# A change to a kernel

A Trainium2 kernel in Tile. Each change is traced through the code before it is run; then its result is given, and at the end why.

## The inputs

From the reference program:

~~~python
D_MODEL = 1024
BATCH = 1
SEQ = 1024
DEPTH = 1
CONV_WIDTH = D_MODEL // 2
CONV_KERNEL = 31
N_HEADS = 8
HEAD_DIM = 64
ATT_WIDTH = N_HEADS * HEAD_DIM
N_BRANCH = 2
D_FF = -(-8 * D_MODEL // (3 * 256)) * 256
IN_COLS = 2 * CONV_WIDTH + 3 * ATT_WIDTH + N_BRANCH * D_MODEL
Q_BLOCK = 128
EPS = 1e-6
kernel_name = "hybrid_conformer_stickbreaking_block"
_drawn_inputs = setup_inputs
def setup_inputs(seed: int = 0) -> dict:
    key = jax.random.key(seed)
    ks = jax.random.split(key, 20)
    D = D_MODEL
    return {
        "x": _normal(ks[0], (BATCH, SEQ, D), 1.0),
        "c": _normal(ks[1], (BATCH, D), 1.0),
        "ada_w": _normal(ks[2], (DEPTH, D, 6 * D), D ** -0.5),
        "ada_b": _normal(ks[3], (DEPTH, 6 * D), 0.02),
        "pre_mix_g": 1.0 + _normal(ks[4], (DEPTH, D), 0.02),
        "post_mix_g": 1.0 + _normal(ks[5], (DEPTH, D), 0.02),
        "pre_ffn_g": 1.0 + _normal(ks[6], (DEPTH, D), 0.02),
        "post_ffn_g": 1.0 + _normal(ks[7], (DEPTH, D), 0.02),
        "w_in": _normal(ks[8], (DEPTH, D, IN_COLS), D ** -0.5),
        "conv_w": _normal(ks[9], (DEPTH, CONV_KERNEL, CONV_WIDTH), CONV_KERNEL ** -0.5),
        "conv_b": _normal(ks[10], (DEPTH, CONV_WIDTH), 0.02),
        "conv_ln_g": 1.0 + _normal(ks[11], (DEPTH, CONV_WIDTH), 0.02),
        "conv_ln_b": _normal(ks[12], (DEPTH, CONV_WIDTH), 0.02),
        "w_conv_out": _normal(ks[13], (DEPTH, CONV_WIDTH, D), CONV_WIDTH ** -0.5),
        "w_att_out": _normal(ks[14], (DEPTH, ATT_WIDTH, D), ATT_WIDTH ** -0.5),
        "w_o": _normal(ks[15], (DEPTH, D, D), D ** -0.5),
        "w_ffn_in": _normal(ks[16], (DEPTH, D, 2 * D_FF), D ** -0.5),
        "w_ffn_out": _normal(ks[17], (DEPTH, D_FF, D), D_FF ** -0.5),
    }
def setup_inputs(seed=0):
    import zlib
    import numpy as np
    out = dict(_drawn_inputs(seed))
    spreads = {}
    factors = {'pre_mix_g': 4.644,
     'post_mix_g': 4.761,
     'pre_ffn_g': 4.712,
     'post_ffn_g': 23.298,
     'conv_b': 6.61,
     'conv_ln_g': 25.892,
     'conv_ln_b': 26.178}
    for name, (base, spread) in spreads.items():
        noise = np.random.default_rng([zlib.crc32(name.encode()), seed]).standard_normal(out[name].shape)
        drawn = base * np.exp(spread * noise) if base else spread * noise
        out[name] = __import__('jax').numpy.asarray(drawn.astype(out[name].dtype))
    for name, factor in factors.items():
        out[name] = (out[name] * factor).astype(out[name].dtype)
    return out
~~~

## The kernel

This version passes the check below. Parts that the changes do not touch are left out, as marked.

~~~python
from collections import deque
from contextlib import ExitStack
from itertools import count
import concourse.bass as bass
import concourse.tile as tile
from concourse import mybir
from concourse._compat import with_exitstack
from concourse.masks import make_identity
F32 = mybir.dt.float32
F32R = mybir.dt.float32r
BF16 = mybir.dt.bfloat16
AF = mybir.ActivationFunctionType
# ... lines 13 to 15 left out
P = 128
D = 1024
T = 1024
KT = D // P
CH = 512
NCH = T // CH
HD = 64
# ... lines 23 to 30 left out
FT = 22
# ... lines 32 to 47 left out
EARLY = 9
# ... lines 49 to 51 left out
NH = KT // 2
# ... lines 53 to 68 left out
def tile_block(ctx: ExitStack, tc: tile.TileContext, xT, vecs, crow, ada1, ada2, win, wv, wcv, wat, wo, w1, w2, cvw, out):
    nc = tc.nc
    act, dve, pool, pe = nc.scalar, nc.vector, nc.gpsimd, nc.tensor
    def mkpool(stack, name, bufs=1, **kw):
        return stack.enter_context(tc.tile_pool(name=name, bufs=bufs, reuse_waits="tile", **kw))
    small = mkpool(ctx, "small")
    wp = mkpool(ctx, "wp", 3)
    hp = mkpool(ctx, "hp", 16)
    dp = ctx.enter_context(tc.tile_pool(name="dp", bufs=1, space=DRAM))
# ... lines 78 to 89 left out
    def load(dst, src):
        nc.sync.dma_start(dst, src)
    def store(dst, src):
        nc.gpsimd.dma_start(dst, src)
# ... lines 94 to 100 left out
    ones = small.tile([P, P], F32, name="ones")
# ... lines 102 to 108 left out
    eps = small.tile([P, 1], F32, name="eps")
    pool.memset(eps, EPS)
    mod = small.tile([P, 48], F32, name="mod")
    scale1 = small.tile([P, KT], F32, name="scale1")
    scale2 = small.tile([P, KT], F32, name="scale2")
# ... lines 114 to 129 left out
        act.activation(dst, ps_sum, AF.Abs_reciprocal_sqrt, bias=eps, scale=1.0 / n)
        act.activation(m, ps_sum, AF.Identity, bias=eps, scale=1.0 / n)
# ... lines 132 to 134 left out
    def copy_to(eng, dst, src):
        if eng is act:
            act.activation(dst, src, AF.Copy)
        else:
            eng.tensor_copy(dst, src)
    def load_w(src, name, hi_eng=act, lo_eng=dve):
        raw = wp.tile([P, T], F32, tag="wraw", name=f"{name}_raw")
        load(raw, src)
        hi = wp.tile([P, T], F32R, tag="whi", name=f"{name}_hi")
        lo = wp.tile([P, T], F32R, tag="wlo", name=f"{name}_lo")
        copy_to(hi_eng, hi, raw)
        lo_eng.tensor_tensor(lo, raw, hi, op=ALU.subtract)
        return hi, lo
    def gemm(banks, w, a, kts, woff=0):
        (whi, wlo), (ahi, alo) = w, a
        kl = list(kts)
        n = len(kl)
        for i, k in enumerate(kl):
            cols = slice(woff + i * P, woff + (i + 1) * P)
# ... lines 154 to 169 left out
    with ExitStack() as s0:
# ... lines 171 to 173 left out
            return p0.tile([P, T], F32, tag="sq", name=name, bufs=2)
        cb = sgp.tile([P, D], F32, name="cb", bufs=1)
        aws, xs, w0s = {}, [], []
# ... lines 177 to 187 left out
        rstd = p0.tile([P, T], F32, name="rstd0")
# ... lines 189 to 194 left out
        with tc.high_priority(offset=SOONER):
# ... lines 196 to 200 left out
            for k in range(KT):
                if k == 0:
                    act.activation(rstd, xs[k], AF.Square)
                else:
                    sq = sq_tile0(f"sq{k}")
# ... lines 206 to 221 left out
        def gemm_k(banks, w, k):
            cols = slice(k * P, (k + 1) * P)
# ... lines 224 to 227 left out
        for k in range(KT):
            with tc.high_priority(offset=SOONER):
                shift, scale = mod[:, k:k + 1], scale1[:, k:k + 1]
# ... lines 231 to 233 left out
                else:
# ... lines 235 to 237 left out
                    act.activation(shift, psh[:, k:k + 1], AF.Identity, bias=vec[:, C_ADAB + k:C_ADAB + k + 1],
                                   scale=1.0)
# ... lines 240 to 244 left out
                hi, lo = (hp.tile([P, T], F32R, tag="act", name=f"{nm}{k}") for nm in ("hhi", "hlo"))
# ... lines 246 to 257 left out
    HK = KT // 2
    GP = dve
# ... lines 260 to 262 left out
    def w_op(name, src, hi_eng, lo_eng):
        t = wp.tile([P, 2, CH], F32R, tag=("whi", "wlo")[next(uid) % 2], name=name)
        copy_to(hi_eng, t[:, 0], src)
        lo_eng.tensor_tensor(t[:, 1], src, t[:, 0], op=ALU.subtract)
        return t[:, 0], t[:, 1]
    def prod0(bank_, w, b, first=True):
        for j in range(HK):
            cols = slice(j * P, (j + 1) * P)
# ... lines 271 to 279 left out
    with ExitStack() as sC:
        pc = mkpool(sC, "pc")
        with ExitStack() as sA:
# ... lines 283 to 305 left out
            def conv(ct):
# ... lines 307 to 310 left out
                for hf in range(2):
                    cv = bank(f"pcv{ct}_{hf}")
                    o = sgp.tile([P, NG // 2, TM], F32, tag="sg", name=f"co{ct}_{hf}", bufs=2)
                    for gi in range(NG // 2):
                        g = hf * (NG // 2) + gi
                        for d in range(SH):
                            n, at = divmod((g * SH + d) * P, T)
                            if n == len(wts):
                                wts.append(wp.tile([P, T], F32, tag="wraw", name=f"cvw{ct}_{n}"))
# ... lines 320 to 322 left out
                    for gi in range(NG // 2):
                        b = C_CB + ct * NG + hf * (NG // 2) + gi
                        act.activation(o[:, gi], cv[:, gi * TM:(gi + 1) * TM], AF.Identity, bias=vec[:, b:b + 1],
                                       scale=1.0)
                    load(u_d[ct][hf * (NG // 2):(hf + 1) * (NG // 2)].rearrange("g p m -> p g m"), o)
            def v_half(hf):
                w = [load_w(wv[hf, g], f"wv{hf}_{g}", act, pool if hf else dve) for g in range(2)]
                tiles = []
                for tb in range(KT):
# ... lines 332 to 335 left out
                    for k in range(KT):
                        whi, wlo = w[k // 4]
# ... lines 338 to 347 left out
            def qk_pair(p):
# ... lines 349 to 351 left out
                A, B = slice(0, HD), slice(HD, P)
# ... lines 353 to 378 left out
            def head(p, hh, qst, kst, klo, vts, oT):
# ... lines 380 to 385 left out
                for ci, c in enumerate(order):
# ... lines 387 to 391 left out
                    for sc in range(nsc - 1, -1, -1):
                        probs = []
                        for i in (2 * c, 2 * c + 1):
                            W = P * (i + 1)
# ... lines 396 to 419 left out
                        for jp in range(min(c, 2 * sc + 1), 2 * sc - 1, -1):
# ... lines 421 to 432 left out
                            for jj in range(2):
                                j = 2 * jp + jj
                                lhs = vts[j][:, hidx].rearrange("p a d -> p (a d)")
                                cols = slice(jj * 256, jj * 256 + 256)
# ... lines 437 to 471 left out
            for i in GPAIRS:
                raw = wp.tile([P, T], F32, tag="wraw", name=f"ew{i}")
                load(raw, win[20 + 2 * i])
                e = [sgp.tile([P, CH], F32, tag="sg", name=f"ee{q}_{i}", bufs=2) for q in range(2)]
                k1 = bank(f"k1_{i}")
# ... lines 477 to 485 left out
    with ExitStack() as sG:
# ... lines 487 to 492 left out
        def st(name):
# ... lines 494 to 506 left out
        for j in range(HK):
# ... lines 508 to 510 left out
            b11, b12, b21, b22 = f[0][:, :CH], f[0][:, CH:], f[1][:, :CH], f[1][:, CH:]
# ... lines 512 to 518 left out
        def pair_load(i):
            wg = wp.tile([P, T], F32, tag="wraw", name=f"gw{i}a")
            load(wg, win[20 + 2 * i])
            wu = wp.tile([P, T], F32, tag="wraw", name=f"gw{i}b")
            load(wu, win[21 + 2 * i])
            pairs[i] = wg, wu
            p1s[i] = xt(f"ga{i}")
            load(p1s[i], e_d0[i])
        def sig_out(t, n, c):
            act.activation(t, t, AF.Sigmoid, bias=0.0, scale=1.0)
            store(s_d[n][:, c * CH:(c + 1) * CH], t)
        def other_five(i):
            wg, wu = pairs[i]
            p1 = p1s[i]
            a11, a12, a21, a22 = wg[:, :CH], wg[:, CH:], wu[:, :CH], wu[:, CH:]
            s1, s2, s3 = (st(f"g{nm}_{i}") for nm in ("s1", "s2", "s3"))
            v, w_, c21 = xt(f"gv_{i}"), xt(f"gw_{i}"), xt(f"gc_{i}")
            dve.tensor_tensor(s1, a21, a22, op=ALU.add)
            dve.tensor_tensor(s2, s1, a11, op=ALU.subtract)
            s2o = w_op(f"s2o_{i}", s2, act, GP)
            dve.tensor_tensor(s3, a11, a21, op=ALU.subtract)
            s4 = s2
            dve.tensor_tensor(s4, a12, s2, op=ALU.subtract)
            ka, kc = bkg(f"ka_{i}"), bkg(f"kc_{i}")
            prod0(ka, s2o, "T2")
            dve.tensor_tensor(v, ka, p1, op=ALU.add)
            prod0(kc, w_op(f"s1o_{i}", s1, act, GP), "T1")
            dve.tensor_tensor(w_, kc, p1, op=ALU.add)
            prod0(ka, w_op(f"s3o_{i}", s3, act, GP), "T3", False)
            dve.tensor_tensor(w_, ka, w_, op=ALU.add)
            sig_out(w_, 2 * i + 1, 1)
            prod0(kc, w_op(f"s4o_{i}", s4, act, dve), "B22", False)
            dve.tensor_tensor(v, kc, v, op=ALU.add)
            sig_out(v, 2 * i, 1)
            prod0(ka, w_op(f"a22_{i}", a22, act, dve), "T4", False)
            dve.tensor_tensor(c21, ka, p1, op=ALU.add)
            sig_out(c21, 2 * i + 1, 0)
        cacc, chi, clo, yc, wcs = [], [], [], [], {}
        def split_r(src, names, hi_eng, lo_eng):
            hi, lo = (hp.tile([P, T], F32R, tag="act", name=nm) for nm in names)
            copy_to(hi_eng, hi, src)
            lo_eng.tensor_tensor(lo, src, hi, op=ALU.subtract)
            return hi, lo
        def ln_all():
            for ct in range(CONVT):
                t = hp.tile([P, T], F32, tag="act", name=f"cr{ct}")
                load(t, channels(u_d[ct]))
                cacc.append(t)
            for c in range(NCH):
                cs = slice(c * CH, (c + 1) * CH)
                la, lm, ls = (hp.tile([P, 2, CH], F32, tag="act", name=f"l{nm}{c}") for nm in "ams")
                s0_, s1_, mean = la[:, 0], la[:, 1], lm[:, 0]
# ... lines 571 to 575 left out
                pe.matmul(pm, ones, s0_, start=True, stop=True)
                act.activation(mean, pm, AF.Copy, bias=0.0, scale=1.0 / 512)
                for ct in range(CONVT):
                    dve.tensor_tensor(cacc[ct][:, cs], cacc[ct][:, cs], mean, op=ALU.subtract)
                    if ct == 0:
                        act.activation(s1_, cacc[ct][:, cs], AF.Square)
                    else:
                        act.activation(ls[:, ct % 2], cacc[ct][:, cs], AF.Square)
                        (dve if c in LN_DVE1 else pool).tensor_tensor(s1_, s1_, ls[:, ct % 2], op=ALU.add)
                pvv = psg.tile([P, CH], F32, tag="ln", name=f"lnv{c}", bufs=1)
                pe.matmul(pvv, ones, s1_, start=True, stop=True)
                rstd_from(s0_, lm[:, 1], s1_, pvv, 512)
                for ct in range(CONVT):
                    dve.tensor_tensor(cacc[ct][:, cs], cacc[ct][:, cs], s0_, op=ALU.mult)
            for ct in range(CONVT):
# ... lines 591 to 593 left out
                act.activation(sg, a, AF.Sigmoid, bias=b_, scale=g)
                act.activation(a, a, AF.Identity, bias=b_, scale=g)
                o = hp.tile([P, T], F32, tag="act", name=f"csil{ct}")
                ar, sr = (t.rearrange("p (r m) -> p r m", r=PH) for t in (a, sg))
                (pool if ct in SILU_POOL else dve).tensor_tensor(
                    o.rearrange("p (m r) -> p r m", r=PH), ar, sr, op=ALU.mult)
                cacc[ct] = o
        a2 = deque(range(2 * KT, 4 * KT))
        def ada2_dots(ins, n):
            for _ in range(n):
                col = a2.popleft()
                w = pg.tile([P, D], F32, tag="f", name=f"ada2_{col}", bufs=2)
                load(w, ada2[col - 2 * KT])
                with tc.issue_after(ins.ins):
                    dot_c(w, cb, col)
        def y_conv(n):
            if n % 2 == 0:
                wcs[n // 2] = load_w(wcv[n // 2], f"wc{n}", act, dve)
            y = flat(ot(f"yc{n}"))
            load(y, s_d[n])
            yb = {c: bkg(f"pyc{n}_{c}") for c in range(NCH)}
            gemm(yb, wcs[n // 2], (chi, clo), range(4), woff=(n % 2) * CH)
            for c in range(NCH):
                cs = slice(c * CH, (c + 1) * CH)
                last = dve.tensor_tensor(y[:, cs], yb[c], y[:, cs], op=ALU.mult)
            yc.append(y)
            return last
        pair_load(GPAIRS[0])
        for q, i in enumerate(GPAIRS):
# ... lines 623 to 628 left out
        for ct in range(CONVT):
            hi, lo = split_r(cacc[ct], (f"chi{ct}", f"clo{ct}"), act, dve)
            chi.append(hi)
            clo.append(lo)
# ... lines 633 to 635 left out
        for p in range(4):
            of = wp.tile([P, T], F32, tag="wraw", name=f"of{p}")
            load(of, o_d[p])
            hi, lo = (flat(ot(f"{nm}{p}", F32R)) for nm in ("ohi", "olo"))
            copy_to(act, hi, of)
            dve.tensor_tensor(lo, of, hi, op=ALU.subtract)
            ohi.append(hi)
            olo.append(lo)
        wa = None
        for n in range(KT):
            if n % 2 == 0:
                wa = load_w(wat[n // 2], f"wa{n}", act, dve)
            sg = [xt(f"sga{n}_{c}") for c in range(NCH)]
            yb = {c: bkg(f"pya{n}_{c}") for c in range(NCH)}
            gemm(yb, wa, (ohi, olo), range(4), woff=(n % 2) * CH)
            y = yc[n]
            for c in range(NCH):
                cs = slice(c * CH, (c + 1) * CH)
                load(sg[c], s_d[8 + n][:, cs])
                last = dve.tensor_tensor(sg[c], yb[c], sg[c], op=ALU.mult)
                dve.tensor_tensor(y[:, cs], y[:, cs], sg[c], op=ALU.add)
            hi, lo = split_r(y, (f"mhi{n}", f"mlo{n}"), act, dve)
            mhi.append(hi)
            mlo.append(lo)
        assert not a2
        add_bias(16, 32)
        fold_gate(gpost1, 16, C_POST1)
        load(cb_d, cb)
    sS.close()
    sM.close()
    po_ = mkpool(ctx, "ops")
    nops = [0]
    def op_tile(name):
        nops[0] += 1
        if nops[0] <= 12:
            return po_.tile([P, 2, CH], F32R, tag="op", name=name, bufs=12)
        return hp.tile([P, 2, CH], F32R, tag="act", name=name)
    def make_op(name, src, hi_eng, lo_eng):
        t = op_tile(name)
        copy_to(hi_eng, t[:, 0], src)
        lo_eng.tensor_tensor(t[:, 1], src, t[:, 0], op=ALU.subtract)
        return t
    HK = KT // 2
    B = {}
    e_d = [dp.tile([P, 2, CH], F32, name=f"e_d{f}") for f in range(EARLY)]
    PINNED = tuple(getattr(mybir.EngineType, e) for e in ("PE", "DVE", "Activation"))
    def pin(start):
        last = {}
        for i in nc.cur_bb.bb.instructions[start:]:
            if i.engine not in PINNED:
                continue
            if i.engine in last:
                tc.add_manual_dep(i, last[i.engine].name,
                                  mybir.DependencyInfo(mybir.DependencyClass.NoSync, mybir.DependencyReason.SCHED_ONLY))
            last[i.engine] = i
    with ExitStack() as sF:
        pv = mkpool(sF, "pv")
        psd = mkpool(sF, "psd", 8, space=PSUM)
        def y2(name, dt=F32):
            return pv.tile([P, 2, CH], dt, tag="y2", name=name, bufs=8)
        def flat2(t):
            return t.rearrange("p a b -> p (a b)")
        def wtmp(name):
# ... lines 699 to 705 stand in the diff
            return r
        def wo_part(bank_, w, c, k0, k1):
            cs = slice(c * CH, (c + 1) * CH)
            for k in range(k0, k1):
                cols = slice(k * P, (k + 1) * P)
# ... lines 711 to 717 stand in the diff
            h2[n, c] = y
            act.activation(y, bank_, AF.Identity, bias=0.0, scale=gpost1[:, n:n + 1])
            if c not in ysum:
# ... lines 721 to 729 stand in the diff
            return ps_sum
        xrt = {}
        def xr_load(c):
            for n in range(0, KT, 2):
                xrt[c, n // 2] = t = po_.tile([P, 2, CH], F32, tag="op", name=f"xr{c}_{n}", bufs=12)
                for q in range(2):
                    load(t[:, q], xT[n + q][:, c * CH:(c + 1) * CH])
        def res_mul(c, n, r):
            dve.tensor_tensor(h2[n, c], h2[n, c], r, op=ALU.mult)
        def res_add(c, n):
            y, xr = h2[n, c], xrt[c, n // 2][:, n % 2]
# ... lines 741 to 757 stand in the diff
        for n in range(KT):
            yb = dbank(f"pwo0_{n}")
            w = load_w(wo[n], f"wo0_{n}", act, dve)
            wo_part(yb, w, 0, 0, KT)
            pairs_w[n] = w
            if n == HK:
                xr_load(0)
            if n < KT - 1:
                last = evac(0, n, yb)
                for col in ((), (32, 33), (34, 35), (36, 37), (38,), (39,), ())[n]:
                    w = flat2(y2(f"ada2_{col}"))
                    load(w, ada2[col - 2 * KT])
                    with tc.issue_after(last.ins):
# ... lines 771 to 983 stand in the diff
            lo_eng.tensor_tensor(t[:, 1], src, t[:, 0], op=ALU.subtract)
            return t[:, 0], t[:, 1]
        def prod(bank_, w, b, first=True):
            hi, lo = w
            for j in range(HK):
                cols = slice(j * P, (j + 1) * P)
                t = B[b, j]
                for s, (st, mv) in enumerate(((hi, 0), (hi, 1), (lo, 0))):
                    pe.matmul(bank_, st[:, cols], t[:, mv], start=(first and j == 0 and s == 0),
                              stop=(j == HK - 1 and s == 2), skip_group_check=not first)
        def w2_forms(j):
            a11, a12, a21, a22 = (wtmp(f"w2r{q}_{j}") for q in range(4))
            for q, t in enumerate((a11, a12, a21, a22)):
                load(t, w2[j][:, q])
            def put(i, src):
                t = y2(f"w2o_{j}_{i}", F32R)
                copy_to(act, t[:, 0], src)
                dve.tensor_tensor(t[:, 1], src, t[:, 0], op=ALU.subtract)
                store(w_d[j][:, i], t.bitcast(F32))
            dve.tensor_tensor(a22, a21, a22, op=ALU.add)
            put(W_S1, a22)
            dve.tensor_tensor(a21, a11, a21, op=ALU.subtract)
            put(W_S3, a21)
            dve.tensor_tensor(a11, a22, a11, op=ALU.subtract)
# ... lines 1008 to 1016 stand in the diff
            early = f < EARLY
            ka, kc = bk("ka"), bk("kc")
            p1s = y2(f"p1_{f}")
            p1, sil0 = p1s[:, 0], p1s[:, 1]
            uw = y2(f"uw_{f}")
            u2, w_ = uw[:, 0], uw[:, 1]
            if early:
                load(p1s, e_d[f])
            else:
                prod(ka, w_op(f"a11_{f}", a11, act, dve), "B11")
                act.activation(p1, ka, AF.Copy)
                kb = bk("kb")
                prod(kb, w_op(f"a12_{f}", a12, act, dve), "B21")
                dve.tensor_tensor(sil0, kb, p1, op=ALU.add)
            act.activation(sil0, sil0, AF.Silu, bias=0.0, scale=1.0)
            def take(dst, src):
                if early:
# ... lines 1034 to 1067 stand in the diff
    with ExitStack() as sG:
        pg = mkpool(sG, "pg")
        psg = mkpool(sG, "psg", 4, space=PSUM)
        def g_tile(name):
            return po_.tile([P, 2, CH], F32, tag="op", name=name, bufs=12)
        def h_tile(name, dt=F32):
            return hp.tile([P, 2, CH], dt, tag="act", name=name)
        def x_tile(name):
            return pg.tile([P, 2, CH], F32, tag="xr", name=name, bufs=4)
        def bank(name):
            return psg.tile([P, CH], F32, tag="main", name=name)
        def op2(name, src, hi_eng, lo_eng, t=None):
            if t is None:
                t = pg.tile([P, 2, CH], F32R, tag="gt", name=name, bufs=GT)
            copy_to(hi_eng, t[:, 0], src)
            lo_eng.tensor_tensor(t[:, 1], src, t[:, 0], op=ALU.subtract)
            return t[:, 0], t[:, 1]
        def wop2(name, src, hi_eng, lo_eng):
            t = wp.tile([P, 2, CH], F32R, tag=("whi", "wlo")[next(uid) % 2], name=name)
            copy_to(hi_eng, t[:, 0], src)
            lo_eng.tensor_tensor(t[:, 1], src, t[:, 0], op=ALU.subtract)
            return t[:, 0], t[:, 1]
        ka = [psg.tile([P, CH], F32, tag="ka", name=f"ka_{n}") for n in range(NH)]
        def mm(dst, w, g, n, first, last, more=False):
            cols = slice(n * P, (n + 1) * P)
            for s, (st, mv) in enumerate(((0, 0), (0, 1), (1, 0))):
                pe.matmul(dst, w[st][:, cols], g[mv], start=first and s == 0, stop=last and s == 2,
                          skip_group_check=more)
        ahead = deque()
        def pull(n):
            while todo and len(ahead) < n:
                fn, j = todo.popleft()
                ahead.append(fn(j))
        def gate_dots(n):
            cbt = wp.tile([P, D], F32, tag="wraw", name=f"cb_{n}")
            load(cbt, cb_d)
            for q in range(2):
                w = wp.tile([P, D], F32, tag="wraw", name=f"ada2_{40 + n + q}")
                load(w, ada2[24 + n + q])
                dot_c(w, cbt, 40 + n + q)
        def sweep(name, prep, first, kc=None):
            bks = [ka, kc or [bank(f"{name}_{n}") for n in range(NH)]]
            kept = []
            for j in range(FH):
                pull(1 + AHEAD)
                ops = prep(j, ahead.popleft())
# ... lines 1114 to 1119 left out
                else:
                    kept.append(ops)
            pull(AHEAD)
            for i in range(2):
                for n in range(NH):
                    for jj, ops in enumerate(kept):
                        mm(bks[i][n], *ops[i], n, False, jj == LASTJ - 1, not first[i])
            return bks[1]
        def add(eng, o, a, b):
            eng.tensor_tensor(o, a, b, op=ALU.add)
        def sub(eng, o, a, b):
            eng.tensor_tensor(o, a, b, op=ALU.subtract)
        X = [g_tile(f"X{j}") for j in range(FH)]
        Y = [h_tile(f"Y{j}") for j in range(FH)]
        T4 = []
        def w_ready(j, i):
            t = wp.tile([P, 2, CH], F32R, tag=("whi", "wlo")[next(uid) % 2], name=f"w2f{i}_{j}")
            load(t.bitcast(F32), w_d[j][:, i])
            return t[:, 0], t[:, 1]
        def load1(j):
            x = X[j]
            w = wp.tile([P, 2, CH], F32, tag="wraw", name=f"wa_{j}")
            load(w, w2[j][:, :2])
            load(x, g_d[j][:, :, 0])
# ... lines 1144 to 1148 left out
        def load2(j):
            x, y = X[j], Y[j]
            ws = w_ready(j, W_S2), w_ready(j, W_S1)
            load(y, g_d[j][:, :, 1])
# ... lines 1153 to 1165 left out
        def prep3(j, ws):
            x, y = X[j], Y[j]
            r = [(ws[0], op2(f"gt3_{j}", y[:, 0], act, dve)), (ws[1], op2(f"gb22_{j}", y[:, 1], act, dve))]
            with tc.high_priority(offset=-LATER):
                T4.append(op2(f"gt4_{j}", x[:, 1], act, dve, h_tile(f"gt4_{j}", F32R)))
            return r
        def load4(j):
            w = wp.tile([P, 2, CH], F32, tag="wraw", name=f"wd_{j}")
            load(w[:, 0], w2[j][:, 3])
# ... lines 1175 to 1185 left out
        def sum_sq(name, ys):
            acc = pg.tile([P, CH], F32, tag="acc", name=name, bufs=2)
            for n, y in enumerate(ys):
                if n == 0:
                    act.activation(acc, y, AF.Square)
                else:
                    sq = sq_tile(f"{name}_{n}")
                    act.activation(sq, y, AF.Square)
                    add(dve, acc, acc, sq)
            return acc
        def finish(c, h, ps_sum, yy, last=None):
            n = ps_sum.shape[-1]
            cols = slice(h * n, (h + 1) * n)
            dcols = slice(c * CH + h * n, c * CH + (h + 1) * n)
            rs = pg.tile([P, CH], F32, tag="rs", name=f"frs{c}{h}", bufs=2)[:, :n]
            m, a = (sq_tile(f"frs{c}{h}{i}")[:, :n] for i in "ma")
            rstd_from(rs, m, a, ps_sum, D)
            for m in range(4):
                xr = xrs[c, m]
                y = ytile[yy[m // 2], m % 2]
                for i in range(2):
                    yi = y[:, i, cols]
                    if c == 0 and m < 2:
                        dve.tensor_tensor(yi, yi, rs, op=ALU.mult)
                    else:
                        src = last[2 * (m - 2) + i][:, cols] if last else yi
                        dve.scalar_tensor_tensor(yi, src, gpost2[:, 2 * m + i:2 * m + i + 1], rs, op0=ALU.mult,
                                                 op1=ALU.mult)
                    add(dve, yi, yi, xr[:, i, cols])
                load(out[2 * m:2 * m + 2, :, dcols].rearrange("n p t -> p n t"), y[:, :, cols])
        xrs = {}
        def load_x1(c, alloc):
            for m in range(4):
                t = alloc(f"xr{c}_{m}")
                for i in range(2):
                    load(t[:, i], x1_d[2 * m + i][:, c * CH:(c + 1) * CH])
# ... lines 1222 to 1227 left out
        for n in range(NH):
            act.activation(c11[n], ka[n], AF.Copy)
        for n in range(NH):
            add(dve, c11[n], b2[n], c11[n])
        with tc.high_priority(offset=-LATER):
            acc0 = sum_sq("acc0", c11)
            for m in range(2):
                load(c11_d[:, 2 * m:2 * m + 2], ytile["c11", m])
        kc = sweep("pb", prep2, (False, True))
        for n in range(NH):
            act.activation(c12[n], ka[n], AF.Copy)
        for n in range(NH):
            act.activation(c22[n], kc[n], AF.Copy)
        add_bias(40, 48)
        fold_gate(gpost2, 40, C_POST2)
        sweep("pc", prep3, (False, False), kc)
# ... lines 1244 to 1247 left out
        W = CH // 2
# ... lines 1249 to 1270 left out
        for h in range(2):
            cols = slice(h * W, (h + 1) * W)
# ... lines 1273 to 1278 left out
            for n in range(NH):
                sq = sq_tile(f"fsq{h}_{n}")[:, :W]
# ... lines 1281 to 1295 left out
def kernel(**inputs):
# ... lines 1297 to 1332 left out
        "wo": _tiles(a["w_o"][0]),
        "w1": _tiles(a["w_ffn_in"][0]),
# ... lines 1335 to 1339 left out
    for name, arr in host.items():
        arr = np.ascontiguousarray(arr)
        arrays[f"in_{name}_dram"] = arr
        args.append(nc.dram_tensor(f"in_{name}_dram", arr.shape, mybir.dt.from_np(arr.dtype), kind="ExternalInput").ap())
    args.append(nc.dram_tensor("out_0_dram", (KT, P, T), F32, kind="ExternalOutput").ap())
# ... lines 1345 to 1349 left out
~~~

## The check

Each version is built for the chip and then run in the instruction-level simulator with its race detector on. The run must end, and the outputs must be finite and agree with the reference within bounds. A version can fail by a data race, a semaphore race, a deadlock, NaN or inf, wrong values, a read of memory that it has not written, or a refusal by the build. The simulator fills memory that was never written with NaN and refuses most reads of bytes that still belong to an earlier tile. Tile gives a tile its slot at its first write; tiles of one tag take their slots in the order in which the code first writes them, while other ready work may be reordered; a deadlock over slots is found when the kernel is built.

## Change 1, to the kernel above

~~~diff
--- before.py
+++ after.py
@@ -699,7 +699,7 @@
             return pv.tile([P, CH], F32, tag="wt", name=name, bufs=9)
         def dbank(name):
             return psd.tile([P, CH], F32, tag="main", name=name)
-        h2, ysum, ynext = {}, {}, {}
+        h2, ysum, ysq, ynext = {}, {}, {}, {}
         def rstd(name, ps_sum):
             r, m, a = (wtmp(f"{name}{i}") for i in ("r", "m", "a"))
             rstd_from(r, m, a, ps_sum, D)
@@ -711,7 +711,7 @@
                 for q, (st, mv) in enumerate(((w[0], mhi), (w[0], mlo), (w[1], mhi))):
                     pe.matmul(bank_, st[:, cols], mv[k][:, cs], start=(k == 0 and q == 0),
                               stop=(k == KT - 1 and q == 2))
-        def evac(c, n, bank_):
+        def evac_a(c, n, bank_):
             if (n % HK, c) not in ynext:
                 ynext[n % HK, c] = y2(f"y{c}_{n % HK}")
             y = ynext[n % HK, c][:, n // HK]
@@ -721,9 +721,14 @@
                 ysum[c] = wtmp(f"ysum{c}")
                 act.activation(ysum[c], bank_, AF.Square)
             else:
-                sq = wtmp(f"ysq{c}_{n}")
-                act.activation(sq, bank_, AF.Square)
-                return dve.tensor_tensor(ysum[c], ysum[c], sq, op=ALU.add)
+                ysq[c, n] = wtmp(f"ysq{c}_{n}")
+                act.activation(ysq[c, n], bank_, AF.Square)
+        def evac_d(c, n):
+            if (c, n) in ysq:
+                return dve.tensor_tensor(ysum[c], ysum[c], ysq[c, n], op=ALU.add)
+        def evac(c, n, bank_):
+            evac_a(c, n, bank_)
+            return evac_d(c, n)
         def total(name, src):
             ps_sum = dbank(name)
             pe.matmul(ps_sum, ones, src, start=True, stop=True)
@@ -741,17 +746,6 @@
             dve.tensor_tensor(y, y, xr, op=ALU.add)
             store(x1_d[n][:, c * CH:(c + 1) * CH], y)
             act.activation(xr, y, AF.Square)
-        def res(c, r, ns):
-            ns = list(ns)
-            res_mul(c, ns[0], r)
-            for n, m in zip(ns, ns[1:] + [None]):
-                if m is not None:
-                    res_mul(c, m, r)
-                res_add(c, n)
-        def scaled(c, n, r):
-            y = h2[n, c]
-            dve.tensor_tensor(y, y, r, op=ALU.mult)
-            act.activation(y, y, AF.Identity, bias=mod[:, 24 + n:25 + n], scale=scale2[:, n:n + 1])
         pairs_w = {}
         cb2 = flat2(y2("cb2"))
         load(cb2, cb_d)
@@ -771,213 +765,6 @@
                         dot_c(w, cb2, col)
         add_bias(32, 40)
         fold_scale(scale2, 32, C_PRE2)
-        begin = len(nc.cur_bb.bb.instructions)
-        WORDER = (5, 6, 7, 4, 3, 2, 1, 0)
-        wes = {}
-        def early_w(f):
-            wes[f] = load_w(w1[f], f"we{f}", act, dve)
-        yb1 = {}
-        def step(k, k0=0, k1=KT):
-            n = WORDER[k]
-            if k0 == 0:
-                yb1[k] = dbank(f"pwo1_{n}")
-            wo_part(yb1[k], pairs_w[n], 1, k0, k1)
-        def step_w(k):
-            n = WORDER[k]
-            pairs_w[n] = load_w(wo[n], f"wo1_{n}", act, dve)
-        def step_out(k):
-            evac(1, WORDER[k], yb1[k])
-        evac(0, KT - 1, yb)
-        step(0, 0, 4)
-        psq = total("psq0", ysum[0])
-        step(0, 4)
-        r = rstd("yrs0", psq)
-        res(0, r, (0, 1, 2))
-        step(1)
-        step_out(0)
-        step_w(3)
-        res(0, r, (3, 4, 5))
-        step(2)
-        step_out(1)
-        res(0, r, (6, 7))
-        step_w(4)
-        xsum = wtmp("xsum0")
-        def xs(n):
-            return xrt[0, n // 2][:, n % 2]
-        dve.tensor_tensor(xsum, xs(0), xs(1), op=ALU.add)
-        dve.tensor_tensor(xsum, xsum, xs(2), op=ALU.add)
-        step(3)
-        step_out(2)
-        for n in range(3, KT):
-            dve.tensor_tensor(xsum, xsum, xs(n), op=ALU.add)
-        step_w(5)
-        step(4, 0, 6)
-        psx = total("psx0", xsum)
-        step(4, 6)
-        step_out(3)
-        step_w(6)
-        xr_load(1)
-        r = rstd("xrs0", psx)
-        scaled(0, 0, r)
-        scaled(0, 1, r)
-        scaled(0, 2, r)
-        step(5)
-        step_out(4)
-        step_w(7)
-        for n in range(3, KT):
-            scaled(0, n, r)
-        B_AT = {n: op_tile(f"b{n}_0") for n in range(KT)}
-        def make_b(n, eng):
-            t, y = B_AT[n], h2[n, 0]
-            copy_to(eng, t[:, 0], y)
-            dve.tensor_tensor(t[:, 1], y, t[:, 0], op=ALU.subtract)
-            B[("B11" if n < HK else "B21"), n % HK] = t
-        for n in range(4):
-            make_b(n, dve)
-        step(6)
-        step_out(5)
-        early_w(0)
-        for n in range(4, 6):
-            make_b(n, act)
-        step(7)
-        step_out(6)
-        early_w(1)
-        for n in range(6, KT):
-            make_b(n, act)
-        es, kbs = {}, {}
-        def ke(f, i):
-            bn = ("B11", "B21")[i]
-            kb = kbs[f, i] = dbank(f"ke{f}_{i}")
-            wf = wes[f]
-            for j in range(HK):
-                cols = slice(i * CH + j * P, i * CH + (j + 1) * P)
-                t = B[bn, j]
-                for q, (st, mv) in enumerate(((0, 0), (0, 1), (1, 0))):
-                    pe.matmul(kb, wf[st][:, cols], t[:, mv], start=(j == 0 and q == 0),
-                              stop=(j == HK - 1 and q == 2))
-        def e_first(f):
-            es[f] = wtmp(f"e0_{f}")
-            act.activation(es[f], kbs[f, 0], AF.Copy)
-            store(e_d[f][:, 0], es[f])
-        def e_second(f):
-            e1 = wtmp(f"e1_{f}")
-            dve.tensor_tensor(e1, kbs[f, 1], es[f], op=ALU.add)
-            store(e_d[f][:, 1], e1)
-        def t2_sub(j):
-            b11, b12, b22 = h2[j, 0], h2[j, 1], h2[HK + j, 1]
-            dve.tensor_tensor(b11, b12, b11, op=ALU.subtract)
-            t2 = t2s[j] = wtmp(f"t2_{j}")
-            dve.tensor_tensor(t2, b22, b11, op=ALU.subtract)
-        def operand(b, j, src):
-            t = op_tile(f"{b}_{j}o")
-            act.activation(t[:, 0], src, AF.Copy)
-            B[b, j] = t
-            return lambda: dve.tensor_tensor(t[:, 1], src, t[:, 0], op=ALU.subtract)
-        t2s = {}
-        ke(0, 0)
-        step_out(7)
-        early_w(2)
-        psq = total("psq1", ysum[1])
-        ke(0, 1)
-        e_first(0)
-        r = rstd("yrs1", psq)
-        res(1, r, (0, 1, 2, 3))
-        ke(1, 0)
-        ke(1, 1)
-        e_first(1)
-        res(1, r, (4, 5, 6, 7))
-        ke(2, 0)
-        ke(2, 1)
-        e_first(2)
-        psx = dbank("psx1")
-        def px(n):
-            pe.matmul(psx, ones, xrt[1, n // 2][:, n % 2], start=(n == 0), stop=(n == KT - 1))
-        for n in range(4):
-            px(n)
-        early_w(3)
-        e_second(0)
-        ke(3, 0)
-        for n in range(4, KT):
-            px(n)
-        early_w(4)
-        e_second(1)
-        ke(3, 1)
-        r = rstd("xrs1", psx)
-        scaled(1, 0, r)
-        scaled(1, 4, r)
-        scaled(1, 1, r)
-        scaled(1, 5, r)
-        e_first(3)
-        early_w(5)
-        ke(4, 0)
-        ke(4, 1)
-        e_first(4)
-        scaled(1, 2, r)
-        scaled(1, 6, r)
-        t2_sub(0)
-        scaled(1, 3, r)
-        scaled(1, 7, r)
-        t2_sub(1)
-        los = [operand("T2", 0, t2s[0])]
-        e_second(2)
-        e_second(3)
-        t2_sub(2)
-        los.append(operand("T2", 1, t2s[1]))
-        t2_sub(3)
-        for j in (2, 3):
-            los.append(operand("T2", j, t2s[j]))
-        early_w(6)
-        ke(5, 0)
-        ke(5, 1)
-        e_first(5)
-        for lo in los:
-            lo()
-        e_second(4)
-        los = [operand("T1", j, h2[j, 0]) for j in range(HK)]
-        early_w(7)
-        ke(6, 0)
-        ke(6, 1)
-        e_first(6)
-        for lo in los:
-            lo()
-        for j in range(HK):
-            b21, b12, b22 = h2[HK + j, 0], h2[j, 1], h2[HK + j, 1]
-            dve.tensor_tensor(b12, b22, b12, op=ALU.subtract)
-            dve.tensor_tensor(b21, b21, t2s[j], op=ALU.subtract)
-        e_second(5)
-        early_w(8)
-        los = [operand("T3", j, h2[j, 1]) for j in range(HK)]
-        ke(7, 0)
-        ke(7, 1)
-        e_first(7)
-        raws = {}
-        def raw_w(f):
-            wg = wp.tile([P, T], F32, tag="wraw", name=f"w1g{f}")
-            load(wg, w1[f])
-            wu = wp.tile([P, T], F32, tag="wraw", name=f"w1u{f}")
-            load(wu, w1[FT + f])
-            raws[f] = wg[:, :CH], wg[:, CH:], wu[:, :CH], wu[:, CH:]
-        raw_w(0)
-        a11, a12, a21, a22 = raws[0]
-        s1, s2 = wtmp("s1_0"), wtmp("s2_0")
-        dve.tensor_tensor(s1, a21, a22, op=ALU.add)
-        dve.tensor_tensor(s2, s1, a11, op=ALU.subtract)
-        sums0 = s1, s2
-        for lo in los:
-            lo()
-        e_second(6)
-        los = [operand("T4", j, h2[HK + j, 0]) for j in range(HK)]
-        for lo in los:
-            lo()
-        ke(8, 0)
-        ke(8, 1)
-        e_first(8)
-        los = [operand("B22", j, h2[HK + j, 1]) for j in range(HK)]
-        for lo in los:
-            lo()
-        e_second(7)
-        e_second(8)
-        pin(begin)
         def w_op(name, src, hi_eng, lo_eng):
             t = wp.tile([P, 2, CH], F32R, tag=("whi", "wlo")[next(uid) % 2], name=name)
             copy_to(hi_eng, t[:, 0], src)
@@ -1008,9 +795,301 @@
             put(W_S2, a11)
             dve.tensor_tensor(a12, a12, a11, op=ALU.subtract)
             put(W_S4, a12)
-        for f in range(FT):
-            if f:
-                raw_w(f)
+        dsh = small.tile([P, HK], F32, name="dsh")
+        dve.tensor_tensor(dsh, mod[:, 24 + HK:24 + KT], mod[:, 24:24 + HK], op=ALU.subtract)
+        begin = len(nc.cur_bb.bb.instructions)
+        WORDER = (5, 6, 7, 4, 3, 2, 1, 0)
+        raws, wes, yb1, kbs, es, T2 = {}, {}, {}, {}, {}, {}
+        B_AT = {n: op_tile(f"b{n}_0") for n in range(KT)}
+        def wl(key, src):
+            raws[key] = wp.tile([P, T], F32, tag="wraw", name=f"w_{key}_raw")
+            load(raws[key], src)
+        def wh(key):
+            hi = wp.tile([P, T], F32R, tag="whi", name=f"w_{key}_hi")
+            copy_to(act, hi, raws[key])
+            wes[key] = hi
+        def wlo(key):
+            lo = wp.tile([P, T], F32R, tag="wlo", name=f"w_{key}_lo")
+            dve.tensor_tensor(lo, raws[key], wes[key], op=ALU.subtract)
+            wes[key] = wes[key], lo
+        def W(k):
+            return f"o{k}"
+        def S(k, k0=0, k1=KT):
+            if k0 == 0:
+                yb1[k] = dbank(f"pwo1_{k}")
+            wo_part(yb1[k], pairs_w[WORDER[k]] if k < 3 else wes[W(k)], 1, k0, k1)
+        def ya(k):
+            evac_a(1, WORDER[k], yb1[k])
+        def yd(k):
+            evac_d(1, WORDER[k])
+        def root(name, ps):
+            r, m, a = (wtmp(f"{name}{i}") for i in "rma")
+            act.activation(r, ps, AF.Abs_reciprocal_sqrt, bias=eps, scale=1.0 / D)
+            act.activation(m, ps, AF.Identity, bias=eps, scale=1.0 / D)
+            def rest():
+                dve.tensor_tensor(a, r, r, op=ALU.mult)
+                dve.scalar_tensor_tensor(a, m, -0.5, a, op0=ALU.mult, op1=ALU.mult)
+                dve.scalar_tensor_tensor(r, a, 1.5, r, op0=ALU.add, op1=ALU.mult)
+                return r
+            return rest
+        def xs(c, n):
+            return xrt[c, n // 2][:, n % 2]
+        def xadd(c, acc, *ns):
+            for n in ns:
+                dve.tensor_tensor(acc, acc, xs(c, n), op=ALU.add)
+        def norm(c, n, r):
+            y = h2[n, c]
+            dve.scalar_tensor_tensor(y, y, scale2[:, n:n + 1], r, op0=ALU.mult, op1=ALU.mult)
+        def shift(n):
+            return mod[:, 24 + n:25 + n]
+        def bh(t, n, c):
+            act.activation(t[:, 0], h2[n, c], AF.Identity, bias=shift(n), scale=1.0)
+        def bl(t, n, c):
+            dve.scalar_tensor_tensor(t[:, 1], h2[n, c], shift(n), t[:, 0], op0=ALU.add, op1=ALU.subtract)
+        def b0h(*ns):
+            for n in ns:
+                bh(B_AT[n], n, 0)
+                B[("B11" if n < HK else "B21"), n % HK] = B_AT[n]
+        def b0l(*ns):
+            for n in ns:
+                bl(B_AT[n], n, 0)
+        def ke(f, i):
+            if i == 0:
+                kbs[f] = dbank(f"ke{f}")
+            for j in range(HK):
+                cols = slice(i * CH + j * P, i * CH + (j + 1) * P)
+                t = B[("B11", "B21")[i], j]
+                for q, (st, mv) in enumerate(((0, 0), (0, 1), (1, 0))):
+                    pe.matmul(kbs[f], wes[f][st][:, cols], t[:, mv], start=(i == 0 and j == 0 and q == 0),
+                              stop=(j == HK - 1 and q == 2), skip_group_check=i > 0)
+        def e(f, i):
+            t = wtmp(f"e{i}_{f}")
+            act.activation(t, kbs[f], AF.Copy)
+            store(e_d[f][:, i], t)
+        def hi_of(b, j, src):
+            B[b, j] = t = op_tile(f"{b}_{j}o")
+            act.activation(t[:, 0], src, AF.Copy)
+        def lo_of(b, j, src):
+            t = B[b, j]
+            dve.tensor_tensor(t[:, 1], src, t[:, 0], op=ALU.subtract)
+        def t12(j):
+            b11, b12, b22 = h2[j, 0], h2[j, 1], h2[HK + j, 1]
+            dve.tensor_tensor(b11, b12, b11, op=ALU.subtract)
+            T2[j] = wtmp(f"t2_{j}")
+            dve.scalar_tensor_tensor(T2[j], b22, shift(HK + j), b11, op0=ALU.add, op1=ALU.subtract)
+            hi_of("T2", j, T2[j])
+        def t3(j):
+            b12, b22 = h2[j, 1], h2[HK + j, 1]
+            dve.scalar_tensor_tensor(b12, b22, dsh[:, j:j + 1], b12, op0=ALU.add, op1=ALU.subtract)
+            hi_of("T3", j, b12)
+        def t4(j):
+            b21 = h2[HK + j, 0]
+            dve.scalar_tensor_tensor(b21, b21, shift(HK + j), T2[j], op0=ALU.add, op1=ALU.subtract)
+            hi_of("T4", j, b21)
+        def b22h(j):
+            B["B22", j] = t = op_tile(f"B22_{j}o")
+            bh(t, HK + j, 1)
+        def b22l(j):
+            bl(B["B22", j], HK + j, 1)
+        for k in (3, 4, 5):
+            wl(W(k), wo[WORDER[k]])
+        evac_a(0, KT - 1, yb)
+        evac_d(0, KT - 1)
+        S(0, 0, 4)
+        psq = total("psq0", ysum[0])
+        S(0, 4)
+        fin = root("yrs0", psq)
+        ya(0)
+        wh(W(3))
+        r = fin()
+        def m(n):
+            dve.tensor_tensor(h2[n, 0], h2[n, 0], r, op=ALU.mult)
+        def a(n):
+            res_add(0, n)
+        m(0)
+        m(1)
+        a(0)
+        m(2)
+        a(1)
+        wlo(W(3))
+        wl(W(6), wo[WORDER[6]])
+        m(3)
+        a(2)
+        S(1)
+        ya(1)
+        wh(W(4))
+        m(4)
+        a(3)
+        wlo(W(4))
+        wl(W(7), wo[WORDER[7]])
+        xsum = wtmp("xsum0")
+        dve.tensor_tensor(xsum, xs(0, 0), xs(0, 1), op=ALU.add)
+        m(5)
+        a(4)
+        m(6)
+        xadd(0, xsum, 2)
+        a(5)
+        yd(1)
+        S(2)
+        ya(2)
+        wh(W(5))
+        xadd(0, xsum, 3, 4)
+        m(7)
+        a(6)
+        a(7)
+        wlo(W(5))
+        wl(0, w1[0])
+        xadd(0, xsum, 5, 6, 7)
+        S(3)
+        ya(3)
+        wh(W(6))
+        S(4, 0, 6)
+        psx = total("psx0", xsum)
+        S(4, 6)
+        fin = root("xrs0", psx)
+        xr_load(1)
+        wlo(W(6))
+        wl(1, w1[1])
+        yd(2)
+        yd(3)
+        r = fin()
+        wh(W(7))
+        for n in range(4):
+            norm(0, n, r)
+            b0h(n)
+        wlo(W(7))
+        wl(2, w1[2])
+        S(5)
+        ya(4)
+        wh(0)
+        norm(0, 4, r)
+        norm(0, 5, r)
+        b0l(0, 1)
+        norm(0, 6, r)
+        norm(0, 7, r)
+        b0h(4, 5, 6, 7)
+        b0l(2, 3)
+        wlo(0)
+        wl(3, w1[3])
+        S(6)
+        ya(5)
+        yd(4)
+        yd(5)
+        b0l(4, 5, 6, 7)
+        ya(6)
+        wh(1)
+        yd(6)
+        S(7)
+        ke(0, 0)
+        ya(7)
+        wlo(1)
+        wl(4, w1[4])
+        yd(7)
+        e(0, 0)
+        psq = total("psq1", ysum[1])
+        ke(1, 0)
+        fin = root("yrs1", psq)
+        wh(2)
+        wlo(2)
+        wl(5, w1[5])
+        ke(0, 1)
+        e(1, 0)
+        e(0, 1)
+        r = fin()
+        def m(n):
+            dve.tensor_tensor(h2[n, 1], h2[n, 1], r, op=ALU.mult)
+        def a(n):
+            res_add(1, n)
+        ke(1, 1)
+        m(0)
+        m(4)
+        a(0)
+        m(1)
+        a(4)
+        m(5)
+        a(1)
+        wh(3)
+        e(1, 1)
+        wlo(3)
+        wl(6, w1[6])
+        ke(2, 0)
+        m(2)
+        a(5)
+        m(6)
+        a(2)
+        e(2, 0)
+        m(3)
+        a(6)
+        m(7)
+        a(3)
+        a(7)
+        xsum = wtmp("xsum1")
+        dve.tensor_tensor(xsum, xs(1, 0), xs(1, 4), op=ALU.add)
+        xadd(1, xsum, 1, 5, 2, 6)
+        ke(3, 0)
+        e(3, 0)
+        psx = dbank("psx1")
+        for i, t in enumerate((xsum, xs(1, 3), xs(1, 7))):
+            pe.matmul(psx, ones, t, start=i == 0, stop=i == 2)
+        wh(4)
+        wlo(4)
+        wl(7, w1[7])
+        ke(2, 1)
+        fin = root("xrs1", psx)
+        e(2, 1)
+        ke(3, 1)
+        wh(5)
+        e(3, 1)
+        ke(4, 0)
+        e(4, 0)
+        r = fin()
+        norm(1, 0, r)
+        norm(1, 4, r)
+        t12(0)
+        norm(1, 1, r)
+        norm(1, 5, r)
+        wlo(5)
+        wl(8, w1[8])
+        t12(1)
+        ke(5, 0)
+        ke(4, 1)
+        e(5, 0)
+        e(4, 1)
+        norm(1, 2, r)
+        norm(1, 6, r)
+        t12(2)
+        wh(6)
+        wlo(6)
+        norm(1, 3, r)
+        norm(1, 7, r)
+        t12(3)
+        ke(5, 1)
+        e(5, 1)
+        wh(7)
+        for j in range(HK):
+            lo_of("T2", j, T2[j])
+        wlo(7)
+        ke(6, 0)
+        e(6, 0)
+        ke(7, 0)
+        e(7, 0)
+        for j in range(HK):
+            hi_of("T1", j, h2[j, 0])
+        ke(6, 1)
+        e(6, 1)
+        ke(7, 1)
+        e(7, 1)
+        for j in range(HK):
+            lo_of("T1", j, h2[j, 0])
+        wh(8)
+        wlo(8)
+        def raw_w(f):
+            wg = wp.tile([P, T], F32, tag="wraw", name=f"w1g{f}")
+            load(wg, w1[f])
+            wu = wp.tile([P, T], F32, tag="wraw", name=f"w1u{f}")
+            load(wu, w1[FT + f])
+            raws[f] = wg[:, :CH], wg[:, CH:], wu[:, :CH], wu[:, CH:]
+        def ffn(f):
             a11, a12, a21, a22 = raws.pop(f)
             def bk(nm):
                 return dbank(f"{nm}_{f}")
@@ -1034,34 +1113,75 @@
                     dve.tensor_tensor(dst, src, p1, op=ALU.add)
                 else:
                     act.activation(dst, src, AF.Copy)
-            if f:
-                s1, s2 = wtmp(f"s1_{f}"), wtmp(f"s2_{f}")
-                dve.tensor_tensor(s1, a21, a22, op=ALU.add)
-                dve.tensor_tensor(s2, s1, a11, op=ALU.subtract)
-            else:
-                s1, s2 = sums0
-            prod(ka, w_op(f"s2o_{f}", s2, act, dve), "T2", early)
+            s1, s2 = wtmp(f"s1_{f}"), wtmp(f"s2_{f}")
+            dve.tensor_tensor(s1, a21, a22, op=ALU.add)
+            dve.tensor_tensor(s2, s1, a11, op=ALU.subtract)
+            s2o = w_op(f"s2o_{f}", s2, act, dve)
+            yield
+            prod(ka, s2o, "T2", early)
+            s1o = w_op(f"s1o_{f}", s1, act, dve)
             take(u2, ka)
-            prod(kc, w_op(f"s1o_{f}", s1, act, dve), "T1")
-            take(w_, kc)
+            yield
+            prod(kc, s1o, "T1")
             s3 = wtmp(f"s3_{f}")
             dve.tensor_tensor(s3, a11, a21, op=ALU.subtract)
-            prod(ka, w_op(f"s3o_{f}", s3, act, dve), "T3", False)
-            dve.tensor_tensor(w_, ka, w_, op=ALU.add)
+            s3o = w_op(f"s3o_{f}", s3, act, dve)
+            take(w_, kc)
+            yield
+            prod(ka, s3o, "T3", False)
             s4 = s2
             dve.tensor_tensor(s4, a12, s2, op=ALU.subtract)
-            prod(kc, w_op(f"s4o_{f}", s4, act, dve), "B22", False)
+            s4o = w_op(f"s4o_{f}", s4, act, dve)
+            dve.tensor_tensor(w_, ka, w_, op=ALU.add)
+            yield
+            prod(kc, s4o, "B22", False)
+            a22o = w_op(f"a22_{f}", a22, act, dve)
             dve.tensor_tensor(u2, kc, u2, op=ALU.add)
             act.activation(u2, u2, AF.Silu, bias=0.0, scale=1.0)
             dve.tensor_tensor(w_, w_, u2, op=ALU.mult)
             store(g_d[f % FH][:, f // FH, 1], w_)
-            prod(ka, w_op(f"a22_{f}", a22, act, dve), "T4", False)
+            yield
+            prod(ka, a22o, "T4", False)
             if early:
                 dve.tensor_tensor(p1, ka, p1, op=ALU.add)
                 dve.tensor_tensor(sil0, p1, sil0, op=ALU.mult)
             else:
                 dve.tensor_tensor(sil0, ka, sil0, op=ALU.mult)
             store(g_d[f % FH][:, f // FH, 0], sil0)
+            yield
+        raw_w(0)
+        t4(0)
+        t4(1)
+        ke(8, 0)
+        e(8, 0)
+        for j in range(2):
+            lo_of("T4", j, h2[HK + j, 0])
+        r0 = ffn(0)
+        next(r0)
+        for j in range(HK):
+            t3(j)
+        ke(8, 1)
+        e(8, 1)
+        next(r0)
+        for j in range(HK):
+            lo_of("T3", j, h2[j, 1])
+        for j in range(HK):
+            b22h(j)
+        next(r0)
+        for j in range(HK):
+            b22l(j)
+        next(r0)
+        for j in (2, 3):
+            t4(j)
+        for j in (2, 3):
+            lo_of("T4", j, h2[HK + j, 0])
+        next(r0)
+        next(r0)
+        pin(begin)
+        for f in range(1, FT):
+            raw_w(f)
+            for _ in ffn(f):
+                pass
             if f in W2_AT:
                 with tc.high_priority(offset=-W2_LATER):
                     w2_forms(W2_AT.index(f))
~~~

### Trace

1. The hunks, in order.
 - `ysq` is added. `evac` is split into `evac_a` (ACT, bank to `y2` and `wt`) and `evac_d` (DVE add).
 - `res` and `scaled` are dropped.
 - The old pinned schedule goes.
 - `dsh` ([P,4], pool `small`) is added, then a new pinned schedule. It touches tags `wraw`/`whi`/`wlo` (3 each), `wt` (9), `op` (12), `act` (16), `y2` (8) and PSUM `main` (8 banks). `ke` now accumulates both halves in one bank. The shift moves from `scaled` into `bh`/`bl`/`t12`/`t3`/`t4`.
 - The FFN body becomes generator `ffn(f)`; trip 0 is interleaved inside the pinned region, and the loop starts at 1.

2. Is the shift still applied everywhere? Now `norm` stores h = y·scale2·r with no shift. B11/B21: `bh` gives hi = h+shift, and `bl` gives (h+shift)−hi. T1 = b12−b11 for equal n, so the shift cancels. T2 = (b22+shift(4+j))−T1. T3 = (b22+dsh_j)−b12, with `dsh` = mod[28+j]−mod[24+j]. T4 = (b21+shift(4+j))−T2. B22 uses `bh`/`bl` at 4+j. All six equal the old forms. `t3` writes h2[j,1] only, so h2[4+j,1] is intact for `b22h`. `mod` columns 24..31 were biased by `add_bias(16, 32)` in the previous section, before `dsh`.

3. Are sums complete? For c=1, WORDER starts with n=5, so `ysum[1]` is n=5 and `ysq` holds seven others. `yd(1)`..`yd(7)` are all called, each after its `ya`, before `total("psq1")`. For c=0, n=0 `evac_d` returns None, but its column tuple is empty, so `last.ins` is not touched. `xsum0` takes 0,1 then 2, 3,4, 5,6,7, each after its `a(n)`, whose last ACT write squares into `xr`. `xsum1` takes 0,4,1,5,2,6, and `psx1` adds 3 and 7: eight terms. `m(n)` precedes `a(n)` in both lists. `m` reads `r` late, but `r` is rebound by the next `fin()` only after `m(7)` or after the last c=1 call.

4. Does `root` keep the Newton step? a=r², a=−0.5·m·a, r=(a+1.5)·r, which is r(1.5−0.5·m·r²), with m = ps/D+eps. It is right, and all operands are SBUF at partition 0.

5. `ke(f,0)` starts the group in bank `kbs[f]`; `e(f,0)` copies a11·B11; `ke(f,1)` continues with `start=False` and `skip_group_check=True`. Can another group clear its bits? The Trainium skill's PSUM page says a first matmul clears one 2 KiB bank's bits, and every [P,512] F32 tile fills its own bank, so `psq1` or another `ke` between the halves does no harm. Reads leave the bits alone. The second copy is a11·B11+a12·B21, the `sil0` that the old DVE add made. Order: e(0,0) comes before ke(0,1), e(4,0) before ke(4,1), e(5,0) before ke(5,1), e(8,0) before ke(8,1). Tile orders the bank's ACT read against the later PE write.

6. Pinning can make slot exhaustion a deadlock, so each tag is walked in program order. `wraw`: W3,W4,W5 fill three slots. W6 follows `wlo(W3)`, W7 follows `wlo(W4)`, key 0 follows `wlo(W5)`, 1 follows W6, 2 follows W7, 3 follows 0, through 8 after `wlo(5)`. `raw_w(0)` needs two, and comes after `wlo(8)`. Closed.

7. `whi`/`wlo`: wo0_5, 6, 7 hold three at the start. `wh(W3)` comes after S(0), W4 after S(1), W5 after S(2), W6 after S(3), W7 after S(4), 0 after S(5), 1 after S(6), 2 after S(7). `wh(3)` needs ke(0,1), emitted earlier; `wh(4)` needs ke(1,1); `wh(5)` needs ke(2,1); `wh(6)` needs ke(3,1); `wh(7)` needs ke(4,1); `wh(8)` needs ke(5,1). Each precedes. The `wlo` writes come later still. In `ffn(0)` keys 6 and 7 are free; only 8 is held until ke(8,1). No cycle.

8. `op`: xr0 takes 4, xr1 takes 4, b0..b3 take 4. b4..b7 need xr0, last used by `xadd(0, xsum, 5, 6, 7)`. `b0h(4, 5, 6, 7)` is later. T2_0..3 are op tiles 9 to 12 and take xr1's slots, last read by the `psx1` matmuls before `t12(0)`. From there `op_tile` uses `act`: T1 (4), T4_0, T4_1, T3 (4), B22 (4), T4_2, T4_3 = 16, the slot count; mhi/mlo are last read by S(7), ahead of T1. Exactly full but not over.

9. `y2`: y0_0..3 and y1_0..3 hold all eight. `ffn(0)` needs p1_0 and uw_0. Does either wait on something behind it? y0_0 is last read by `lo_of("T4", 0, ...)` and y0_1 by `lo_of("T4", 1, ...)`, both emitted before `next(r0)`. So the load into p1_0 and the SILU behind it have slots, and uw_0 takes the second. y0_2 and y0_3 stay until the later `t4(2)`, `t4(3)`, with nothing waiting on them inside the region.

10. `wt`, nine slots. Early peak: ysum1, ysq2, ysq3, r, m, then a. Around `yrs1`: r, m, a plus e0_0, e0_1, e1_0, six, the e tiles freed by stores that no pinned engine blocks. Late: t2_0..3, xrs1 r and two or three e tiles. In `ffn(0)`: t2_2, t2_3, s1, s2, s3 and e tiles. None reaches ten. PSUM: yb1[7], kbs[0], kbs[1], psq1 together, later kbs[8], ka, kc; under eight.

11. The generator: six yields, and six `next(r0)` calls, so the final store is emitted and no StopIteration rises. T3 lo precedes the fourth `next`, B22 lo the fifth, T4_2/T4_3 lo the sixth. `take(u2, ka)` is emitted before T3 adds to ka, and `take(w_, kc)` before B22. `s4` overwrites `s2` after `s2o` was made. `raws[0]` is rebound to the four slices before the first `next`. The p1 load reads `e_d[0]`, whose two stores come earlier, in DRAM tiles that Tile tracks.

12. The loop now skips `if f in W2_AT` for f=0. W2_AT's values are in left-out lines; if 0 were in it, the four forms of one `w_d` tile would be missing. The printed lines do not show that. `dsh` adds 16 bytes of payload; the total cannot be formed. `w_op`, `prod` and `w2_forms` are defined before their use; `W` as a function is rebound to `CH // 2` only in the last section. No remaining printed line calls `res` or `scaled`.

13. Forecast: values, slots and bank lifetimes close. The riskiest new access is the p1_0 load inside the pinned region while `y2` is full; it closes by `lo_of("T4", j, h2[HK + j, 0])` for j=0,1 placed ahead of `next(r0)`. The remaining risk is the unseen W2_AT. A pass is expected.

Verdict before the run: it passes the check (chance of passing: 84 in 100).

### Result

The version passed the check.

## Why change 1 passed

A near version deadlocked:

~~~text
DeadlockException: Deadlock detected!
Tile p1_0_7288 (needed by I-7290, InstDMACopy from kernel.py::91) is waiting for a slot of tag 'y2' of pool 'pv' (bufs=8); all of that tag's slots are held by y0_0_6199, y0_1_6234, y0_2_6276, y0_3_6318, y1_0_6686, y1_1_6537, y1_2_6588, y1_3_6639.
Tile w1u1_7445 (needed by I-7446, InstDMACopy from kernel.py::91) is waiting for a slot of tag 'wraw' of pool 'wp' (bufs=3); all of that tag's slots are held by w1g0_7266, w1g1_7443, w1u0_7268.
If the tiles on a line above must be live at the same time, raise bufs= for their tag or give some of them another tag.
  line 1461, in kernel: with tile.TileContext(nc, schedule_with_timeline_sim=True) as tc:
~~~

From that version to this one:

~~~diff
--- before.py
+++ after.py
@@ -1151,7 +1151,11 @@
             yield
         raw_w(0)
-        r0 = ffn(0)
+        t4(0)
+        t4(1)
         ke(8, 0)
         e(8, 0)
+        for j in range(2):
+            lo_of("T4", j, h2[HK + j, 0])
+        r0 = ffn(0)
         next(r0)
         for j in range(HK):
@@ -1168,7 +1172,7 @@
             b22l(j)
         next(r0)
-        for j in range(HK):
+        for j in (2, 3):
             t4(j)
-        for j in range(HK):
+        for j in (2, 3):
             lo_of("T4", j, h2[HK + j, 0])
         next(r0)
~~~

The easiest break is the `y2` tag: 8 slots, all held by `y0_0`..`y0_3` and `y1_0`..`y1_3` when `raw_w(0)` is emitted. In `ffn(0)`, the first `next(r0)` emits `load(p1s, e_d[f])` and, on ACT, the Silu of `sil0`, which reads `p1_0`. `pin(begin)` chains the ACT, DVE and PE instructions of the region, each engine's own in emitted order.

In this version `t4(0)`, `t4(1)` and `lo_of("T4", j, h2[HK + j, 0])` for j = 0, 1 stand before that first `next(r0)`. They are the last readers of `y0_0` and `y0_1`, since the T1 reads of `h2[j, 0]` come earlier. Two slots fall free, for `p1_0` and then `uw_0`.

The near version had all four `t4` calls after the fourth `next(r0)`. Its message names `p1_0_7288` waiting for `y2`, held by those eight tiles. The load needed a slot and the Silu needed the load. The ACT halves of T4 and B22, whose readers would release `y0` and `y1`, were pinned behind the Silu: a cycle. The second line of the message, `w1u1_7445`, is likely a consequence, because `ffn(0)` still holds `w1g0` and `w1u0`.

The deciding rule is slot at first write plus the pinned order. It comes from the check's description, the code and the message.

On a chip. No chip run of this version is shown, and a pass in the simulator leaves that open.

The trace in hindsight. The forecast was right. Step 9 decided it: eight holders, two released by the j = 0, 1 T4 reads before `next(r0)`, matching the holders that the near version's message lists. Recounts hold: six yields against six `next(r0)` calls, 16 `act` tiles, 12 tiles through `op_tile`'s `op` branch, eight terms in the `psx1` sum. Step 12 rested on the left-out W2_AT; the pass settles that skipping `f in W2_AT` at f = 0 loses nothing the check needs. It also settles the space total that step 12 could not form.

To carry over. When a pinned region takes in work that first-writes tiles of a full tag, check that the last readers of enough of that tag's holders are emitted before the first pinned instruction that depends on the new tiles.
